# A change to a kernel

A Trainium2 kernel in raw Bass. Each change is traced through the code before it is run; then its result is given, and at the end why.

## The inputs

From the reference program:

~~~python
D_MODEL = 1024
BATCH = 1
SEQ = 256
DEPTH = 2
CTX_LEN = 256
GRID_W = 64
RET_HEADS = 4
RET_DK = 128
RET_DV = 128
RET_W = RET_HEADS * RET_DV
RET_CHUNK = 128
NA_HEADS = 8
NA_DH = 64
NA_W = NA_HEADS * NA_DH
NA_WIN_ROWS = 8
NA_WIN_COLS = 16
NA_ROW_BLOCK = 8
GQA_HEADS = 8
GQA_KV_HEADS = 2
GQA_DH = 64
GQA_W = GQA_HEADS * GQA_DH
GQA_KV_W = GQA_KV_HEADS * GQA_DH
Q_BLOCK = 128
ROPE_THETA = 10000.0
EPS = 1e-6
N_BRANCH = 3
IN_SPLITS = (RET_W, RET_W, RET_W, RET_W, NA_W, NA_W, NA_W, NA_W, GQA_W, GQA_KV_W, GQA_KV_W, GQA_W, N_BRANCH * D_MODEL)
IN_COLS = 4 * RET_W + 4 * NA_W + 2 * GQA_W + 2 * GQA_KV_W + N_BRANCH * D_MODEL
N_MIXERS = 2
N_A = (DEPTH + 1) // 2
N_B = DEPTH // 2
D_FF = 2816
LRU_WIDTH = D_MODEL
LRU_HEADS = 16
LRU_HEAD_DIM = LRU_WIDTH // LRU_HEADS
LRU_C = 8.0
CONV_WIDTH = 4
SG_WIDTH = D_MODEL
SG_HEADS = 8
SG_HEAD_DIM = SG_WIDTH // SG_HEADS
CHUNK = 128
NORM_EPS = 1e-6
_drawn_inputs = setup_inputs
def setup_inputs(seed=0):
    out = dict(first_inputs(seed))
    for name, value in second_inputs(seed + 1).items():
        if name != "x":
            out[name + "_2"] = value
    return out
def setup_inputs(seed=0):
    import zlib
    import numpy as np
    out = dict(_drawn_inputs(seed))
    spreads = {}
    factors = {'norm_w': 2.894,
     'ret_gn_w': 5.487,
     'na_rpb': 8.0,
     'q_norm_w': 8.0,
     'k_norm_w': 8.0,
     'rec_gate_a_b_2': 60.81,
     'rec_gate_x_b_2': 32.919,
     'sg_v_norm_2': 3.601}
    for name, (base, spread) in spreads.items():
        noise = np.random.default_rng([zlib.crc32(name.encode()), seed]).standard_normal(out[name].shape)
        drawn = base * np.exp(spread * noise) if base else spread * noise
        out[name] = jnp.asarray(drawn.astype(out[name].dtype))
    for name, factor in factors.items():
        out[name] = (out[name] * factor).astype(out[name].dtype)
    return out
~~~

## The kernel

This version passes the check below. Parts that the changes do not touch are left out, as marked.

~~~python
from contextlib import ExitStack
import numpy as np
import concourse.bass as bass
from concourse import mybir
F32 = mybir.dt.float32
F32R = mybir.dt.float32r
ALU = mybir.AluOpType
ACT = mybir.ActivationFunctionType
AX_X = mybir.AxisListType.X
P = 128
D = 1024
KC = D // P
SEQ = 256
BOTH = 2 * SEQ
DEPTH = 2
GRID_W = 64
# ... lines 17 to 21 left out
RAW = 6
# ... lines 23 to 25 left out
IN_AT = dict(zip(
    "rq rk rv rg nq nk nv ng gq gk gv gg mg".split(),
# ... lines 28 to 41 stand in the diff
            found = [tile] + ada[:count]
            del ada[:count]
# ... lines 44 to 67 stand in the diff
                out += [("ffn_g", layer, f, i), ("ffn_u", layer, f, i)]
            out += [("ffn_o", layer, f, r) for r in range(FC)]
# ... lines 70 to 75 left out
TILES = tile_order()
NT = len(TILES)
SPLIT_TILES = [t for t, tile in enumerate(TILES) if tile[0] != "ada"]
# ... lines 79 to 98 left out
        elif kind in ("gq", "gg"):
            out[t] = column_tile(a["w_in"][layer], IN_AT[kind] + GQA_COLS[n])
        elif kind in IN_AT:
# ... lines 102 to 104 left out
        elif kind in ("w_na_o", "w_ret_o"):
# ... lines 106 to 108 left out
        elif kind in ("ffn_g", "ffn_u"):
# ... lines 110 to 131 left out
PARAMS = [("c", 8), ("c_ctx", 8), ("ada_b", 48), ("norm_w", 16), ("ret_gn_w", 8), ("q_norm_w", 2), ("k_norm_w", 2),
# ... lines 133 to 135 left out
PARAM_AT = dict(zip([n for n, _ in PARAMS], np.cumsum([0] + [w for _, w in PARAMS]).tolist()))
# ... lines 137 to 180 left out
class Step:
    def __init__(self, kind, n, rows=None, m_spread=None, spread=None, chunks=None, first=None, last=None,
                 units=None, how=None, add_n=None, at=None, b=None, base=None, before=None, bias=None, blocks=None,
                 bn_at=None, br=None, branch=None, c=None, cols=None, dc=None, evac=None, f=None,
                 first_half=None, g=None, gate=None, h=None, half_n=None, hp=None, j=None, job=None, k=None,
                 key_at=None, keys=None, layer=None, live=None, m=None, m_n=None, mixer=None, norm=None,
                 o_use=None, outs=None, part=None, s_use=None, slot=None, src=None, t=None,
                 t_use=None, t_uses=None, tile=None, turn=None, u=None, up=None, what=None, out=None):
        self.kind, self.n = kind, n
        self.rows, self.m_spread, self.spread = rows, m_spread, spread
        self.chunks, self.first, self.last, self.units, self.how = chunks, first, last, units, how
        self.add_n, self.at, self.b, self.base = add_n, at, b, base
        self.before, self.bias, self.blocks, self.bn_at = before, bias, blocks, bn_at
        self.br, self.branch, self.c, self.cols = br, branch, c, cols
        self.dc, self.evac, self.f, self.first_half = dc, evac, f, first_half
        self.g, self.gate, self.h, self.half_n = g, gate, h, half_n
        self.hp, self.j, self.job, self.k = hp, j, job, k
        self.key_at, self.keys, self.layer, self.live = key_at, keys, layer, live
        self.m, self.m_n, self.mixer, self.norm = m, m_n, mixer, norm
        self.o_use, self.outs, self.part, self.s_use = o_use, outs, part, s_use
        self.slot, self.src, self.t = slot, src, t
        self.t_use, self.t_uses, self.tile, self.turn = t_use, t_uses, tile, turn
        self.u, self.up, self.what, self.out = u, up, what, out
class Schedule:
    def __init__(self):
        self.steps = []
# ... lines 207 to 211 left out
        self.hold = True
        self.half = 0
# ... lines 214 to 220 stand in the diff
        n = self.counts.get(kind, 0)
        self.counts[kind] = n + 1
        return n
    def use(self, bank):
        n = self.uses.get(bank, 0)
        self.uses[bank] = n + 1
        return n
    def add(self, kind, **fields):
        step = Step(kind=kind, n=self.count(kind), **fields)
        self.steps.append(step)
        return step
# ... lines 232 to 237 left out
    def flush(self):
        self.steps += self.lagged
        self.lagged = []
    def split_ahead(self, t):
        if self.hold:
            return
        done = t - sum(tile[0] == "ada" for tile in TILES[:t])
        while self.split_n < min(NS, done + self.ahead + 1):
            n = SPLIT_TILES[self.split_n]
            since = sum(tile[0] != "ada" for tile in TILES[max(n - RAW + 1, 0):t])
            if n >= RAW and not since and self.split_n > done:
                break
            self.add("split", t=n)
            self.split_n += 1
    def fill(self, slots=1):
        for _ in range(slots):
# ... lines 254 to 260 left out
    def later(self, parts, add_step):
        self.due.append([parts, add_step])
# ... lines 263 to 300 left out
    def close_pair(self):
# ... lines 302 to 304 left out
        self.split_ahead(self.tile - 1)
# ... lines 306 to 311 stand in the diff
                   first_half=first_half, half_n=self.count("half") if first_half else None, **fields)
        base = 0 if blocks == KC else 4 * self.half
# ... lines 314 to 319 stand in the diff
        for part in (parts if blocks == KC else (2, 2)):
            self.add("product", job=job, at=at, part=part, base=base)
            at += part
# ... lines 323 to 332 stand in the diff
    groups = []
    first = {"h": h_norm}
    def src():
        return dict(src="h", norm=first.pop("h", None))
    def proj(what, n):
        return s.product(what, n=n, **src())
    def key(name, g, job=None):
        g.k_job = s_add_evac(job or proj(name, BOTH), "key", g)
    def value(name, g, job=None, wait=2, bank="M"):
        job = job or proj(name, BOTH)
        g.v_evac = s.add_after_split("value_rows", job=job, g=g)
        def turn():
            use = s.use(bank)
            g.v_turn = s.add("value_turn", evac=g.v_evac, g=g, m=use if bank == "M" else None,
                             t_use=use if bank == "T" else None)
        s.later(wait, turn)
# ... lines 349 to 353 left out
        job = proj(name, live)
# ... lines 355 to 362 left out
    def softmax_units(g):
# ... lines 364 to 391 left out
        after = dict(zip(units, units[1:] + [None]))
# ... lines 393 to 402 left out
        slots = [lambda: scores(units[0]), rest, lambda: s.add("scale_probs", u=units[0])]
# ... lines 404 to 416 left out
    def retention_units(g):
        def slot(j):
            def run():
# ... lines 420 to 438 left out
    for c in range(4):
        g = new_group("na", c)
        g.bias = s.bias.pop(c) if c in s.bias else s.add("bias", layer=layer, c=c)
# ... lines 442 to 451 left out
        if layer == 0 and c == 0:
# ... lines 453 to 477 stand in the diff
    def merge(branch, q, last_out):
        br = ("na", "ret", "gqa").index(branch)
        mg = []
# ... lines 481 to 488 stand in the diff
            job = s.product(f"w_{branch}_o", n=live, src=f"o_{branch}", blocks=4, norm=None, parts=None,
                            outs=last_out)
            st = s.add("merge", job=job, dc=dc, br=br, gate=mg[i], cols=live,
                       add_n=s.count("add") if br else None, m_n=s.count("m") if br == 2 else None)
            merged["mg"][dc % 2] = st
    na = [g for g in groups if g.branch == "na"]
# ... lines 495 to 499 left out
    def norm_job(name, g, what, n):
        job = proj(name, n)
# ... lines 502 to 506 left out
        def spread(st):
            st.spread = s.add("head_spread", norm=st, g=g, what=what, cols=n, m=s.use("M"))
            s.later(1, lambda: rotate(st))
        def rotate(st):
            rot = s.add("rotate", norm=st, g=g, what=what, m=s.use("M"))
            if what == "key":
                g.k_rot = rot
            else:
# ... lines 515 to 532 stand in the diff
        s.background = [rest] * (5 if layer else 3) * (c == 0) + softmax_units(g)
        if c == 3:
            merge("ret", 3, ret[-1])
    gqa = [g for g in groups if g.branch == "gqa"]
# ... lines 537 to 543 left out
    if layer:
# ... lines 545 to 547 left out
        for dc in range(KC):
# ... lines 549 to 553 left out
            if dc >= 3:
                norm_part(s, norm, dc - 3)
        return norm
    norm = new_norm(s, live)
    for dc in range(KC):
        job = s.product("w_out", n=live, src="m", norm=None)
        up = s.add("gated_residual", job=job, dc=dc, layer=layer, cols=live)
# ... lines 561 to 582 stand in the diff
    if norm.part is None:
        norm.m, norm.part = s.use("M"), 0
    s.add("norm_part", norm=norm, at=i)
def norm_mean(s, norm):
# ... lines 587 to 593 left out
def square(s, norm, k, chunks, up, after_split=False):
    add = s.add_after_split if after_split else s.add
# ... lines 596 to 600 left out
    st = add("square", norm=norm, k=k, blocks=chunks, up=up, first=i == 0, last=last, slot=i % 2,
             before=norm.units[i - 2] if i >= 3 and not on_pe else None, outs=None,
             add_n=s.count("sq_add") if summed else None)
# ... lines 604 to 620 left out
    st = s.add("normed", norm=norm, k=k, h=s.count("h") if split else None)
    if split:
        st.how = shift_by(norm, k)
        st.at = s.count("shift_" + st.how)
# ... lines 625 to 637 left out
    norm.how, norm.layer = "ada", 0
# ... lines 639 to 680 left out
    for layer in range(DEPTH):
# ... lines 682 to 693 left out
    for layer in range(DEPTH):
# ... lines 695 to 710 left out
    ffn = s.add("ffn", t=s.tile, norm=norm, job=s.uses["G"], s_use=s.uses["S"])
    s.tile += 2 * FC
    s.split_n += 2 * FC + 1
    after = new_norm(s, SEQ, how, weight, adds)
# ... lines 715 to 745 left out
        job = s.product("rec_r", n=SEQ, src="h", norm=None, bank="S" if n == 3 else "G")
# ... lines 747 to 750 left out
        job = s.product("rec_y", n=SEQ, src="h", norm=None)
# ... lines 752 to 754 left out
        for _ in range(3):
# ... lines 756 to 842 left out
    after = new_norm(s, SEQ, "h", weight, "dve")
# ... lines 844 to 865 left out
        job = s.product("sg_v", n=SEQ, src="h", norm=None, bank="S" if n == 3 else "G")
        s.add("sg_v", job=job, c=n, norm=norm)
        up = s.add_after_split("sg_gelu", c=n)
        square(s, vnorm, n, 1, up, after_split=True)
# ... lines 870 to 872 left out
        job = s.product("sg_u", n=SEQ, src="h", norm=None)
# ... lines 874 to 894 left out
def block_kernel(nc, weights, first, params, consts, tokens, rpb, gate_a, gate_x, spatial, spatial_b, out):
    schedule = build_schedule()
    steps = schedule.steps
    ctx = ExitStack()
    with ctx:
        def sb(name, shape, dt=F32, stack=None):
            return (stack or ctx).enter_context(nc.sbuf_tensor(name, shape, dt))
        def sem(name):
            return ctx.enter_context(nc.semaphore(name))
# ... lines 904 to 906 left out
        raw = sb("raw", [P, RAW, D], stack=ring)
# ... lines 908 to 914 left out
        c_silu = sb("c_silu", [P, KC, 32])
        ada = sb("ada", [P, DEPTH, 24, 2])
# ... lines 917 to 926 left out
        square = sb("square", [P, 2, BOTH])
# ... lines 928 to 936 left out
        def hb(name, shape, dt=F32, stack=None):
            return sb(name, shape, dt, stack or hybrid)
# ... lines 939 to 944 left out
        bias = hb("bias", [P, 2, 2, 6 * GRID_W])
# ... lines 946 to 964 left out
        m_hi = hb("m_hi", [P, KC, BOTH], F32R, attention)
        m_lo = hb("m_lo", [P, KC, BOTH], F32R, attention)
        attention.close()
        early = hb("early", [P, 10, D], stack=attention)
        attention.close()
        hb("reserved", [P, 8 * BOTH + 4 * BOTH + 2 * BOTH + BOTH + 4 * BOTH + 12 * P])
# ... lines 971 to 982 stand in the diff
        mean_var = hb("mean_var", [P, 4, 2])
        ret_rs = hb("ret_rs", [P, 4])
        hybrid.close()
        branch_sum = square
# ... lines 987 to 1014 left out
        bank = [ctx.enter_context(nc.psum_tensor(f"bank{i}", [P, 512], F32)) for i in range(8)]
        G, S, T, O, M = bank[0:2], bank[2:4], bank[4:6], bank[6], bank[7]
        raw_landed = [sem(f"raw_landed{i}") for i in range(RAW)]
        g_free = [sem("g_free0"), sem("g_free1")]
        s_free = [sem("s_free0"), sem("s_free1")]
        t_free = [sem("t_free0"), sem("t_free1")]
# ... lines 1021 to 1023 left out
        tile_used = sem("tile_used")
        half_used = sem("half_used")
        s_full = sem("s_full")
        t_full = sem("t_full")
# ... lines 1028 to 1036 left out
        tok_landed = [sem(f"tok_landed{i}") for i in range(4)]
        c_zero = sem("c_zero")
# ... lines 1039 to 1044 stand in the diff
        prescaled = sem("prescaled")
        shifted = sem("shifted")
        set_up_dve = sem("set_up_dve")
        set_up_act = sem("set_up_act")
# ... lines 1049 to 1055 left out
        h_lo_ready = sem("h_lo_ready")
# ... lines 1057 to 1186 left out
        Q_SCALE = {"na": DH ** -0.5, "ret": 1.0}
        K_SCALE = {"na": 1.0, "ret": float(np.float32(P) ** np.float32(-0.5))}
        DECAY = 3 * P
        out_bank = [M, T[0], T[1], O]
        s_jobs = [st.job for st in steps if st.kind == "product" and st.at == 0 and st.job.s_use is not None]
# ... lines 1192 to 1198 stand in the diff
            for i in (0, 1, 3):
                sp.dma_start(x[:, 2 * i:2 * i + 2, :], tokens[:, 2 * i:2 * i + 2, :]).then_inc(tok_landed[i], 16)
            for k in range(KC):
                for c in range(2):
                    sp.dma_start(first_tiles[2 * k + c], first[2 * k + c, :, :]).then_inc(first_landed[k], 16)
                if k == 0:
                    for t in range(2):
                        sp.dma_start(raw[:, t, :], weights[t, :, :]).then_inc(raw_landed[t], 16)
            for t in range(2, RAW):
                sp.dma_start(raw[:, t, :], weights[t, :, :]).then_inc(raw_landed[t], 16)
            sp.dma_start(con[:, EARLY:], consts[:, EARLY:]).then_inc(tab_landed, 16)
            full = NT // RAW
            with sp.Fori(0, full - 1) as r:
                for i in range(RAW):
                    sp.wait_ge(tile_used, r * RAW + (i + 1))
                    sp.dma_start(raw[:, i, :], weights[r * RAW + (RAW + i), :, :]).then_inc(raw_landed[i], 16)
            for t in range(full * RAW, NT):
                sp.wait_ge(tile_used, t - RAW + 1)
                sp.dma_start(raw[:, t % RAW, :], weights[t, :, :]).then_inc(raw_landed[t % RAW], 16)
# ... lines 1218 to 1220 left out
            sp.wait_ge(cols_stored, 16 * KC // 2)
        @block.gpsimd
# ... lines 1223 to 1228 stand in the diff
            def bias_step(st):
                slot = st.c % 2
                if reader[slot] is not None:
# ... lines 1232 to 1239 stand in the diff
                if st.n == 0:
                    pool.wait_ge(h_lo_ready, KC)
# ... lines 1242 to 1247 stand in the diff
                fwd, bwd, cross, cross_b = (decay_s[:, i, :] for i in range(4))
                pool.affine_select(out=fwd, in_=fwd, compare_op=ALU.is_ge, fill=0.0, base=-P,
# ... lines 1250 to 1255 left out
            def ret_out_step(st):
# ... lines 1257 to 1260 left out
            def rotate_step(st):
# ... lines 1262 to 1264 left out
            def merge_step(st):
# ... lines 1266 to 1269 left out
                pool.tensor_tensor(v, v, branch_sum[:, st.dc % 2, 0:st.cols], ALU.add).then_inc(added, 1)
# ... lines 1271 to 1274 left out
            def norm_mean_step(st):
                pool.wait_ge(set_up_pool, 2)
                row_rstd_of(st.norm.m, st.norm.cols // P)
            def head_norm_step(st):
                row_rstd_of(st.m, 2 * st.cols // P)
            def square_step(st):
# ... lines 1281 to 1287 left out
            def ffn_step(st):
# ... lines 1289 to 1292 left out
                def scale(i, r=None):
# ... lines 1294 to 1310 left out
            def mixer_parameters(st):
                if st.n % 2:
                    return
                pool.wait_ge(h_lo_ready, st.norm.chunks[KC - 1].h + 1)
# ... lines 1315 to 1322 left out
                else:
# ... lines 1324 to 1330 stand in the diff
                if st.kind == "scores" and st.u.bias:
                    reader[st.u.g.c % 2] = 2 * st.u.bias_n + 1
                if st.kind in run:
                    run[st.kind](st)
        @block.scalar
        def _(act):
# ... lines 1337 to 1341 left out
            nc.scalar.activation(c_silu[:, :, 0], P_("c"), ACT.Silu).then_inc(set_up_act, 1)
            nc.scalar.activation(c_silu[:, :, 1], P_("c_ctx"), ACT.Silu).then_inc(set_up_act, 1)
# ... lines 1344 to 1346 left out
            def split(t):
                if t >= NT:
                    return
                act.wait_ge(raw_landed[t % RAW], 16 * (t // RAW + 1))
                n = SPLIT_NO[t]
# ... lines 1352 to 1357 stand in the diff
                act.wait_ge(set_up_act, 4)
                nc.scalar.activation(lam[:, 1, :], lam[:, 0, :], ACT.Exp, scale=-1.0).then_inc(set_up_act, 1)
                act.wait_ge(set_up_act, 5)
                act.wait_ge(set_up_dve, 1)
                nc.scalar.activation(lam[:, 0, :], lam[:, 1, :], ACT.Ln, bias=lam[:, 2, 0:1]).then_inc(set_up_act, 1)
            def square_step(st):
# ... lines 1364 to 1381 left out
            def normed_step(st):
# ... lines 1383 to 1387 left out
                if norm.layer:
                    act.wait_ge(ada_set, sections[1, 0])
                for j in range(2):
                    at = slice(SEQ * j, SEQ * j + SEQ)
                    ins = nc.scalar.activation((m if st.how == "act" else h_hi)[:, k, at], m[:, k, at], ACT.Identity,
                                               bias=ada[:, norm.layer, k, j:j + 1],
                                               scale=1.0 if st.how == "mult" else ada_a[:, k, j:j + 1])
# ... lines 1395 to 1399 left out
                nc.scalar.activation(h_hi[:, k, :], m[:, k, :], ACT.Copy).then_inc(h_hi_ready, 1)
            def evacuate_step(st):
                g, n = st.g, st.job.cols
                act.wait_ge(*complete(st.job))
                dst = g_buf(g, "q" if st.what == "query" else "k")
                scale = (Q_SCALE if st.what == "query" else K_SCALE)[g.branch]
                nc.scalar.activation(dst[:, 0, 0:n], G[st.job.n % 2][:, 0:n], ACT.Copy, scale=scale)\
                    .then_inc(qk_hi, 1)
            def rotate_step(st):
                dst, n = g_buf(st.g, "k" if st.what == "key" else "q"), st.norm.cols
                act.wait_ge(rot_sum, st.n + 1)
                nc.scalar.activation(dst[:, 0, 0:n], head_out[:, st.n % 2, 0:n], ACT.Copy).then_inc(rot_hi, 1)
# ... lines 1412 to 1516 left out
            def conv_step_act(st):
# ... lines 1518 to 1521 left out
                nc.scalar.activation(r_conv[:, c, :], r_pad[:, c, 0:SEQ], ACT.Identity, bias=par[:, b:b + 1],
                                     scale=par[:, at:at + 1]).then_inc(conv_tap, 1)
# ... lines 1524 to 1532 left out
            def rec_root_step(st):
                act.wait_ge(root_in, st.c + 1)
                v = th[:, 2 * st.c:2 * st.c + 2, :]
                nc.scalar.activation(v, v, ACT.Sqrt, scale=-1.0).then_inc(root_out, 1)
# ... lines 1537 to 1541 left out
            def rec_high_step(st):
                act.wait_ge(mix_ready, st.c + 1)
                nc.scalar.activation(mix_hi[:, 2 * st.c:2 * st.c + 2, :], mix_t[:, :, :], ACT.Copy).then_inc(mix_hi_ready, 1)
            def mix_split(c, n):
                act.wait_ge(mix_ready, n + 1)
                nc.scalar.activation(mix_hi[:, c, :], mix_t[:, n % 2, :], ACT.Copy).then_inc(mix_hi_ready, 1)
# ... lines 1548 to 1555 left out
            def sg_turn_step(st):
                act.wait_ge(t_full, st.t_use + 1)
                nc.scalar.activation(sg_vt[:, st.c % 2, :], T[st.t_use % 2][:, 0:SEQ], ACT.Copy)\
                    .then_inc(t_free[st.t_use % 2], 1)
            def sg_mix_step(st):
                mix_split(st.c, KC // 2 + st.n)
            run = {"split": split_step, "square": square_step, "set_up": set_up_step, "split_high": split_step,
                   "normed": normed_step, "weigh": weigh_step, "evacuate": evacuate_step, "value_rows": value_rows_step,
                   "gate": gate_step, "merge_gate": merge_gate_step, "merge": merge_step, "scores": scores_step,
                   "turn_probs": turn_probs_step, "turn_high": turn_high_step, "decay": decay_step,
                   "head_evacuate": head_evacuate_step, "rotate": rotate_step, "ffn": ffn_step,
                   "rec_gates": rec_gates_step, "split_x": split_x_step, "rec_decay": rec_decay_step, "rec_square": rec_square_step, "rec_root": rec_root_step,
                   "conv": conv_step_act, "rec_gelu": rec_gelu_step, "rec_high": rec_high_step, "sg_gelu": sg_gelu_step, "sg_u_gelu": sg_u_gelu_step, "sg_turn": sg_turn_step,
                   "sg_mix": sg_mix_step}
            for st in steps:
                if st.kind in run:
                    run[st.kind](st)
        @block.vector
        def _(dve):
# ... lines 1575 to 1581 left out
            def set_up_rest_step(st):
                if st.at == 0:
                    dve.wait_ge(set_up_act, 3)
# ... lines 1585 to 1591 left out
                dve.wait_ge(set_up_act, 6)
# ... lines 1593 to 1617 left out
            def ada_pair_step(st):
# ... lines 1619 to 1626 left out
                dve.tensor_copy(pair_rows(k), T[k % 2][:, 0:SEQ]).then_inc(pair_copied, 1)
            def ada_pair_turn_step(st):
                k = st.k
                dve.wait_ge(pair_turned, k + 1)
                if k:
                    dve.wait_ge(ada_set, k)
                else:
                    dve.wait_ge(par_landed, 16)
                at, nw = PARAM_AT["ada_b"], PARAM_AT["norm_w"] + k
                b = par[:, at:at + 2 * KC].rearrange("p (c k) -> p c k", c=2)[:, :, k].unsqueeze(2).to_broadcast([P, 2, 2])
                dst = ada[:, 0, 0:2 * KC, :].rearrange("p (c k) j -> p c k j", c=2)[:, :, k, :]
                dve.tensor_tensor(dst, T[k % 2][:, SEQ:SEQ + 4].rearrange("p (c j) -> p c j", c=2), b, ALU.add)\
                    .then_inc(ada_set, 1)
                dve.wait_ge(ada_set, k + 1)
# ... lines 1641 to 1656 stand in the diff
                dve.wait_ge(ada_set, sections[st.layer, 1])
                for j in range(2):
                    dve.scalar_tensor_tensor(out=ada_a[:, :, j], in0=ada[:, st.layer, KC:2 * KC, j], scalar=1.0,
                                             in1=par[:, at:at + KC], op0=ALU.add, op1=ALU.mult).then_inc(a_ready, 1)
            def norm_mean_step(st):
# ... lines 1662 to 1703 left out
            def split_x_step(st):
# ... lines 1705 to 1707 left out
                dve.scalar_tensor_tensor(out=h_low[:, k, :], in0=x[:, k, 0:SEQ], scalar=norm_weight(st.norm, k),
                                         in1=h_hi[:, k, 0:SEQ].bitcast(F32), op0=ALU.mult, op1=ALU.subtract)\
                    .then_inc(h_lo_ready, 1)
# ... lines 1711 to 2041 left out
            def spatial_weights_step(st):
                for i in range(2):
                    dve.wait_ge(t_full, st.t_uses[i] + 1)
                    dve.tensor_copy(ws_t[:, 4 * i:4 * i + 4, :],
                                    T[st.t_uses[i] % 2][:, :].rearrange("p (h d) -> p h d", h=4))\
                        .then_inc(t_free[st.t_uses[i] % 2], 1)
            def sg_mix_step(st):
# ... lines 2049 to 2059 left out
                dve.wait_ge(u_ready, c + 1)
                dve.tensor_tensor(mix_t[:, c % 2, :], mix_t[:, c % 2, :], sg_u[:, c, :], ALU.mult)\
# ... lines 2062 to 2068 stand in the diff
                   "fold_weights": fold_weights_step,
                   "evacuate": evacuate_step, "scores": scores_step,
                   "scale_probs": scale_probs_step, "turn_out": turn_out_step, "turn_low": turn_low_step, "ret_scores": ret_scores_step,
                   "ret_out": ret_out_step, "ret_norm": ret_norm_step, "head_norm": head_norm_step,
                   "head_spread": head_spread_step, "rotate": rotate_step, "ffn": ffn_step,
# ... lines 2074 to 2080 left out
        def _(pe):
# ... lines 2082 to 2088 left out
            def high_half(bank, t, j, both, start, stop):
                at = slice(P * j, P * j + P)
                return nc.tensor.matmul(bank[:, :], w_hi[:, SPLIT_NO[t] % SPLIT, at], both, start=start, stop=stop,
                                        skip_group_check=True)
            def low_half(bank, t, j, hi, stop):
                at = slice(P * j, P * j + P)
                return nc.tensor.matmul(bank[:, 0:SEQ], w_lo[:, t % RAW, at], hi, start=False, stop=stop,
                                        skip_group_check=True)
            def product_step(st):
                job = st.job
                n = job.cols
                dst = bank_of(job)[:, 0:n]
# ... lines 2101 to 2109 left out
                for i in range(st.at, st.at + st.part):
                    if job.src == "h":
                        if job.norm:
                            pe.wait_ge(h_lo_ready, job.norm.chunks[i].h + 1)
# ... lines 2114 to 2118 left out
                            pe.wait_ge(m_lo_ready, m_waited[0])
                        hi, lo = m_hi[:, i, 0:n], m_lo[:, i, 0:n]
# ... lines 2121 to 2129 stand in the diff
                        pe.wait_ge(set_up_busy, 1)
                    ones = w_hi[:, SPLIT - 1, 0:BOTH]
                    for _ in range(st.part):
                        nc.tensor.matmul(G[0][:, :], ones[:, 0:P], ones, start=True, stop=True)
                    return
# ... lines 2135 to 2154 stand in the diff
                    pe.wait_ge(set_up_act, 2)
                pe.wait_ge(first_landed[k], 32)
                if k >= 2:
                    pe.wait_ge(ada_set, k - 1)
# ... lines 2159 to 2164 left out
            def ada_pair_turn_step(st):
# ... lines 2166 to 2176 left out
            def norm_mean_step(st):
# ... lines 2178 to 2182 left out
            def sums(norm, u, start, stop):
                c = norm.cols
                if norm.add_n == "fold":
                    for b in range(c // P):
                        ins = nc.tensor.matmul(M[:, 2 * b:2 * b + 2], square_of(u)[:, P * b:P * b + P],
                                               fold_cols[:, u.k, :], start=start and b == 0, stop=stop,
                                               skip_group_check=True)
# ... lines 2190 to 2196 left out
            def norm_part_step(st):
# ... lines 2198 to 2407 left out
            def row_block(tile, c, dcs):
                for dc in dcs:
                    dst = out_bank[dc // 2][:, SEQ * (dc % 2):SEQ * (dc % 2) + SEQ]
# ... lines 2411 to 2415 left out
            def row_down_step(st):
# ... lines 2417 to 2419 left out
                if st.last:
                    ins.then_inc(tile_used, 1)
            def row_last_step(st):
# ... lines 2423 to 2428 left out
                for dc in (0, 2):
                    row_block(b, KC - 1, (dc, dc + 1)).then_inc(bank_full, 1)
                row_block(a, KC - 2, (4, 5))
                row_block(b, KC - 1, (4, 5)).then_inc(bank_full, 1)
                row_block(a, KC - 2, (6, 7)).then_inc(tile_used, 1)
                row_block(b, KC - 1, (6, 7)).then_inc(tile_used, 1)
            def spatial_weights_step(st):
                pe.wait_ge(ws_cut, 1)
                pe.wait_ge(down_added, 3 * KC)
                for i in range(2):
                    u = st.t_uses[i]
                    pe.wait_ge(t_free[u % 2], u // 2)
                    for h in range(4):
                        ins = nc.tensor.transpose(T[u % 2][:, P * h:P * h + P], ws[:, 4 * i + h, :], ident)
                    ins.then_inc(t_full, 1)
            def sg_turn_step(st):
                pe.wait_ge(v_normed, st.c + 1)
                pe.wait_ge(t_free[st.t_use % 2], st.t_use // 2)
# ... lines 2447 to 2449 left out
                ins.then_inc(t_full, 1)
            def sg_mix_step(st):
                pe.wait_ge(*t_out(st.turn.t_use))
                pe.wait_ge(s_free[st.s_use % 2], st.s_use // 2)
                for b in range(2):
# ... lines 2455 to 2461 stand in the diff
                   "head_spread": head_spread_step, "rotate": rotate_step, "ffn": ffn_step, "down": down_step, "rec_gates": rec_gates_step,
                   "row_down": row_down_step, "row_last": row_last_step, "spatial_weights": spatial_weights_step, "sg_turn": sg_turn_step, "sg_mix": sg_mix_step}
            for st in steps:
                if st.kind in run:
                    run[st.kind](st)
def kernel(**inputs):
# ... lines 2468 to 2484 left out
    args = [nc.dram_tensor(f"in_{n}", v.shape, F32, kind="ExternalInput").ap() for n, v in arrays.items()]
    args.append(nc.dram_tensor("out", (P, KC, SEQ), F32, kind="ExternalOutput").ap())
# ... lines 2487 to 2489 left out
~~~

## The check

Each version is built for the chip and then run in the instruction-level simulator with its race detector on. The run must end, and the outputs must be finite and agree with the reference within bounds. A version can fail by a data race, a semaphore race, a deadlock, NaN or inf, wrong values, a read of memory that it has not written, or a refusal by the build. The simulator fills memory that was never written with NaN and refuses most reads of bytes that still belong to an earlier tile.

## Change 1, to the kernel above

~~~diff
--- before.py
+++ after.py
@@ -28,14 +28,14 @@
     np.cumsum([0, 512, 512, 512, 512, 512, 512, 512, 512, 512, 128, 128, 512]).tolist(),
 ))
 GQA_COLS = [np.r_[DH * c:DH * c + DH, DH * (c + 4):DH * (c + 4) + DH] for c in range(4)]
-ADA_BESIDE = [(0, 2), (1, 0), (1, 1)]
-ADA_LAST = (1, 2)
-ADA_SLOTS = [0] * 4 + [2, 0] * 12
+ADA = [(0, 2), (1, 0), (1, 1), (1, 2)]
+ADA_SLOTS = [0] * 4 + [2, 1, 1, 1, 1, 1, 1] * 4
+ADA_CTX = 3
 REC_TILES = [(kind, n) for kind in ("rec_r", "rec_y", "rec_o") for n in range(KC)]
 def tile_order():
     out = []
     for layer in range(DEPTH):
-        ada = [("ada", *section, k) for section in ADA_BESIDE for k in range(KC)] if layer == 0 else []
+        ada = [("ada", *section, k) for section in ADA for k in range(KC)] if layer == 0 else []
         slots = list(ADA_SLOTS) if layer == 0 else [0] * len(ADA_SLOTS)
         def beside(tile):
             count = slots.pop(0)
@@ -44,24 +44,21 @@
             return found
         for c in range(4):
             for n, name in enumerate(("nk", "nv", "nq", "ng")):
-                out.append((name, layer, c))
+                out += beside((name, layer, c))
         for h in range(4):
             for n, name in enumerate(("rk", "rv", "rq", "rg")):
                 out += beside((name, layer, h))
         for q in range(4):
-            out += beside(("mg", layer, KC + 2 * q)) + beside(("mg", layer, KC + 2 * q + 1))
-            out.append(("w_na_o", layer, q))
-        out += beside(("gk", layer, 0)) + beside(("gv", layer, 0))
+            out += [("mg", layer, KC + 2 * q), ("mg", layer, KC + 2 * q + 1), ("w_na_o", layer, q)]
+        out += [("gk", layer, 0), ("gv", layer, 0)]
         for c in range(4):
-            out += beside(("gq", layer, c)) + beside(("gg", layer, c)) if c == 0 else [("gq", layer, c), ("gg", layer, c)]
+            out += [("gq", layer, c), ("gg", layer, c)]
             for q in {0: [], 1: [0], 2: [1], 3: [2, 3]}[c]:
                 out += [("mg", layer, 2 * q), ("mg", layer, 2 * q + 1), ("w_ret_o", layer, q)]
         for q in range(4):
             out += [("mg", layer, 2 * KC + 2 * q), ("mg", layer, 2 * KC + 2 * q + 1), ("w_gqa_o", layer, q)]
         for n in range(KC):
             out.append(("w_out", layer, n))
-            if layer == 0 and n % 2:
-                out += [("ada", *ADA_LAST, k) for k in (n - 1, n)]
     for layer in range(DEPTH):
         for f in (0, 1):
             for i in range(FC):
@@ -214,7 +211,6 @@
         self.background = []
         self.due = []
         self.lagged = []
-        self.section = None
         self.bias = {}
         self.bn = 0
     def count(self, kind):
@@ -306,6 +302,9 @@
     def product(self, what, src, n, blocks=KC, parts=(3, 3, 2), bank="G", **fields):
         kind = TILES[self.tile][0]
         assert kind == what, (kind, what, self.tile)
+        beside = []
+        while blocks == KC and self.tile + len(beside) + 1 < NT and TILES[self.tile + len(beside) + 1][0] == "ada":
+            beside.append(self.tile + len(beside) + 1)
         first_half = blocks < KC and self.half == 0
         job = Step(kind="job", n=self.use("G") if bank == "G" else None,
                    s_use=self.use("S") if bank == "S" else None, tile=self.tile, src=src, cols=n, blocks=blocks, what=what,
@@ -314,6 +313,7 @@
         if base == 0:
             self.split_ahead(self.tile)
         self.flush()
+        job.u = [self.ada_sum(t) for t in beside]
         at = 0
         if self.hold:
             parts = (2, 3, 3)
@@ -323,10 +323,19 @@
             self.part_done()
             self.fill()
         if blocks == KC:
-            self.tile += 1
+            self.tile += 1 + len(beside)
         else:
             self.tile, self.half = self.tile + self.half, 1 - self.half
+        for st in job.u:
+            if st.k == KC - 1:
+                self.later(3, lambda st=st: self.ada_fold(st.c))
         return job
+    def ada_sum(self, t):
+        _, layer, c, k = TILES[t]
+        return self.add("ada_sum", tile=t, c=ADA.index((layer, c)), k=k)
+    def ada_fold(self, section):
+        u = self.add("ada_fold", c=section, t_use=self.use("T"))
+        self.later(1, lambda: self.add("ada_turn", u=u, layer=ADA[section][0], c=ADA[section][1]))
 def schedule_layer(s, layer, h_norm, first_jobs=None):
     live = BOTH if layer == 0 else SEQ
     blocks = live // P
@@ -453,25 +462,14 @@
             s.add("set_up")
         s.drain()
         s.background = softmax_units(g)
-    ada = [(section, k) for section in ADA_BESIDE for k in range(KC)] if layer == 0 else []
-    slots = list(ADA_SLOTS) if ada else [0] * len(ADA_SLOTS)
-    def ada_tiles():
-        count = slots.pop(0)
-        for section, k in ada[:count]:
-            ada_tile(s, section, k)
-        del ada[:count]
     for h in range(4):
         g = new_group("ret", h)
         if h == 0:
             g.decay = s.add("decay", g=g)
         key("rk", g)
-        ada_tiles()
         value("rv", g)
-        ada_tiles()
         query("rq", g)
-        ada_tiles()
         gate("rg", g)
-        ada_tiles()
         s.drain()
         s.background = retention_units(g)
     merged = {"mg": [None, None]}
@@ -481,8 +479,6 @@
         for dc in (2 * q, 2 * q + 1):
             job = proj("mg", live)
             mg.append(s.add_after_split("merge_gate", job=job, slot=dc % 2, before=merged["mg"][dc % 2], cols=live))
-            if branch == "na":
-                ada_tiles()
         if branch == "gqa":
             s.drain()
         for i, dc in enumerate((2 * q, 2 * q + 1)):
@@ -515,18 +511,12 @@
                 g.q_rot = rot
         s.later(2 if not layer or what == "query" and g.c == 0 else 1 if what == "key" else 3, norm)
     norm_job("gk", kv, "key", BOTH)
-    ada_tiles()
     value("gv", kv, wait=2 if layer else 3, bank="T" if layer else "M")
-    ada_tiles()
     for c in range(4):
         g = new_group("gqa", c)
         g.kv = kv
         norm_job("gq", g, "query", live)
-        if c == 0:
-            ada_tiles()
         gate("gg", g)
-        if c == 0:
-            ada_tiles()
         for q in {0: [], 1: [0], 2: [1], 3: [2]}[c]:
             merge("ret", q, ret[-1])
         s.drain()
@@ -561,22 +551,7 @@
         square(s, norm, dc, 1, up, after_split=True)
         if dc == KC - 1:
             norm_part(s, norm, 0)
-        if layer == 0 and dc % 2:
-            for k in (dc - 1, dc):
-                ada_tile(s, ADA_LAST, k)
     return norm
-def ada_tile(s, section, k):
-    if k == 0:
-        s.section = Step("section", s.count("section"), layer=section[0], c=section[1], t_use=s.use("T"))
-    s.flush()
-    if section != ADA_LAST or k < KC - 2:
-        s.split_ahead(s.tile)
-    s.add("ada_tile", tile=s.tile, u=s.section, k=k)
-    s.tile += 1
-    if k == KC - 1:
-        done = s.section
-        done.tile = s.tile - 1
-        s.later(1, lambda: s.add("ada_turn", u=done))
 def new_norm(s, cols, how=None, weight=None, adds="pool"):
     return Step("norm", s.count("norm"), cols=cols, how=how, layer=weight, units=[], chunks=[], add_n=adds)
 def norm_part(s, norm, i):
@@ -971,12 +946,11 @@
         first_tiles = [early[:, i, :] for i in range(10)]
         half_tanh, head_sq = scaled[:, 0, :], scaled[:, 1, :]
         merge_tanh = hb("merge_tanh", [P, 2, BOTH])
-        turned_m = merge_tanh[:, 0, 0:SEQ]
-        turned_b = bias[:, 0, 0, 0:SEQ]
         work = hb("work", [P, 4, BOTH])
         probs, probs_t = work[:, 0:2, :], work[:, 2:4, :]
         first_tiles += [early_o[:, i, :] for i in range(4)]
         first_tiles += [work[:, 2 * i:2 * i + 2, :].rearrange("p a b -> p (a b)") for i in range(2)]
+        pick = hb("pick", [P, 64])
         abs_dif = hb("abs_dif", [P, 3 * P])
         row_stat = hb("row_stat", [P, 3, 4])
         bn = hb("bn", [P, 4, 6])
@@ -1039,6 +1013,11 @@
         strip_set = sem("strip_set")
         pair_full = sem("pair_full")
         pair_copied = sem("pair_copied")
+        pick_set = sem("pick_set")
+        ada_x = sem("ada_x")
+        ada_ctx = sem("ada_ctx")
+        ada_added = sem("ada_added")
+        ada_summed = sem("ada_summed")
         pair_turned = sem("pair_turned")
         ada_set = sem("ada_set")
         set_up_busy = sem("set_up_busy")
@@ -1192,7 +1171,14 @@
         r_jobs = [st.job for st in steps if st.kind == "conv_in"]
         y_jobs = [st.job for st in steps if st.kind == "rec_y"]
         v_jobs = [st.job for st in steps if st.kind == "sg_v"]
-        sections = {(st.u.layer, st.u.c): KC + st.n + 1 for st in steps if st.kind == "ada_turn"}
+        sections = {(st.layer, st.c): KC + st.n + 1 for st in steps if st.kind == "ada_turn"}
+        def ada_sums(section, cond):
+            at = 4 * (section % 2) + 2 * cond
+            return m[:, at:at + 2, :].rearrange("p a b -> p (a b)")
+        def ada_product(st):
+            return (merge_tanh, branch_sum)[ctx_adds(st) % 2][:, :, :].rearrange("p a b -> p (a b)")
+        def ctx_adds(st):
+            return (KC - 1) * st.c + st.k - 1
         block = ctx.enter_context(nc.Block())
         @block.sync
         def _(sp):
@@ -1223,6 +1209,9 @@
         def _(pool):
             pool.memset(w_hi[:, SPLIT - 1, 0:BOTH].bitcast(F32), 1.0).then_inc(set_up_busy, 1)
             pool.memset(c_silu[:, :, :], 0.0).then_inc(c_zero, 1)
+            pool.memset(pick[:, :], 0.0).then_inc(pick_set, 1)
+            pool.wait_ge(pick_set, 1)
+            pool.memset(pick[:, 31:32], 1.0).then_inc(pick_set, 1)
             pool.memset(eps[:, :], EPS).then_inc(set_up_pool, 1)
             pool.memset(neg_half[:, :], -0.5).then_inc(set_up_pool, 1)
             reader = [None, None]
@@ -1232,8 +1221,6 @@
                     pool.wait_ge(biased, reader[slot] + 1)
                 if st.n == 0:
                     pool.wait_ge(first_landed[KC - 1], 32)
-                if st.layer and st.c < 2:
-                    pool.wait_ge(ada_set, sections[1, 1])
                 pool.dma_start(bias[:, slot, :, :], rpb[st.layer, st.c]).then_inc(bias_landed[slot], 16)
                 pool.wait_ge(tab_landed, 16)
                 pool.wait_ge(bias_landed[slot], 16 * (st.n // 2 + 1))
@@ -1242,6 +1229,14 @@
                 b = bias[:, slot, :, :].rearrange("p h (r c) -> p (h r) c", r=6)
                 window = C_("window").unsqueeze(1).to_broadcast([P, 12, GRID_W])
                 pool.tensor_tensor(b, b, window, ALU.add).then_inc(bias_ready, 1)
+            def ada_sum_step(st):
+                if st.c >= ADA_CTX or st.k == 0:
+                    return
+                pool.wait_ge(ada_ctx, st.n + 1)
+                if ctx_adds(st):
+                    pool.wait_ge(ada_added, ctx_adds(st))
+                v = ada_sums(st.c, 1)
+                pool.tensor_tensor(v, v, ada_product(st), ALU.add).then_inc(ada_added, 1)
             def decay_step(st):
                 n = st.n
                 pool.wait_ge(decay_exp, 4 * n + 4)
@@ -1324,7 +1319,7 @@
                     pool.dma_start(ws[:, :, :], spatial.rearrange("h p q -> p h q")).then_inc(mix_landed, 16)
                     rows = spatial_b.rearrange("h p -> (h p)").partition_broadcast(P)
                     pool.dma_start(ws_b[:, :, :].rearrange("p h q -> p (h q)"), rows).then_inc(mix_landed, 16)
-            run = {"square": square_step, "norm_mean": norm_mean_step, "head_norm": head_norm_step, "bias": bias_step, "decay": decay_step, "ret_out": ret_out_step,
+            run = {"square": square_step, "norm_mean": norm_mean_step, "head_norm": head_norm_step, "bias": bias_step, "ada_sum": ada_sum_step, "decay": decay_step, "ret_out": ret_out_step,
                    "rotate": rotate_step, "merge": merge_step,
                    "ffn": ffn_step}
             for st in steps:
@@ -1352,6 +1347,19 @@
                 if n >= SPLIT:
                     act.wait_ge(tile_used, SPLIT_TILES[n - SPLIT] + 1)
                 nc.scalar.activation(w_hi[:, n % SPLIT, :], raw[:, t % RAW, :], ACT.Copy).then_inc(hi_ready, 1)
+            def ada_sum_step(st):
+                if st.c >= ADA_CTX:
+                    return
+                if st.n == 0:
+                    act.wait_ge(h_lo_ready, KC)
+                    act.wait_ge(set_up_act, 2)
+                if st.k == 0 and st.c >= 2:
+                    act.wait_ge(ada_summed, st.c - 1)
+                if st.k and ctx_adds(st) >= 2:
+                    act.wait_ge(ada_added, ctx_adds(st) - 1)
+                act.wait_ge(raw_landed[st.tile % RAW], 16 * (st.tile // RAW + 1))
+                dst = ada_product(st) if st.k else ada_sums(st.c, 1)
+                nc.scalar.activation(dst, raw[:, st.tile % RAW, :], ACT.Copy, scale=c_silu[:, st.k, 1:2]).then_inc(ada_ctx, 1)
             def set_up_step(st):
                 nc.scalar.activation(log_g[:, 0, :], P_("decay"), ACT.Exp).then_inc(set_up_act, 1)
                 nc.scalar.activation(lam[:, 0, :], P_("rec_lambda"), ACT.Abs).then_inc(set_up_act, 1)
@@ -1641,16 +1649,30 @@
                 dve.scalar_tensor_tensor(out=ada_a[:, k, :], in0=ada[:, 0, KC + k, :], scalar=1.0,
                                          in1=par[:, nw:nw + 1].to_broadcast([P, 2]), op0=ALU.add, op1=ALU.mult)\
                     .then_inc(a_ready, 1)
+            def ada_sum_step(st):
+                c = c_silu[:, st.k, 0:1]
+                tile, v = raw[:, st.tile % RAW, :], ada_sums(st.c, 0)
+                if st.n == 0:
+                    dve.wait_ge(h_lo_ready, KC)
+                    dve.wait_ge(set_up_act, 2)
+                if st.k == 0 and st.c >= 2:
+                    dve.wait_ge(ada_set, KC + st.c - 1)
+                dve.wait_ge(raw_landed[st.tile % RAW], 16 * (st.tile // RAW + 1))
+                if st.k == 0:
+                    dve.tensor_scalar(v, tile, c, None, ALU.mult).then_inc(ada_x, 1)
+                    return
+                dve.wait_ge(ada_x, st.n)
+                dve.scalar_tensor_tensor(out=v, in0=tile, scalar=c, in1=v, op0=ALU.mult, op1=ALU.add).then_inc(ada_x, 1)
             def ada_turn_step(st):
                 u = st.u
-                at = PARAM_AT["ada_b"] + 24 * u.layer + KC * u.c
-                dve.wait_ge(tile_used, u.tile + 1)
+                at = PARAM_AT["ada_b"] + 24 * st.layer + KC * st.c
+                dve.wait_ge(ada_summed, u.n + 1)
                 dve.wait_ge(ada_set, KC + st.n)
-                turned = turned_m if (u.layer, u.c) == ADA_LAST else turned_b
+                turned = ada_sums(u.c, 0)[:, 0:SEQ]
                 dve.transpose(turned, T[u.t_use % 2][:, 0:SEQ]).then_inc(t_free[u.t_use % 2], 1)
                 dve.wait_ge(*t_out(u.t_use))
                 b = par[:, at:at + KC].unsqueeze(2).to_broadcast([P, KC, 2])
-                dve.tensor_tensor(ada[:, u.layer, KC * u.c:KC * u.c + KC, :],
+                dve.tensor_tensor(ada[:, st.layer, KC * st.c:KC * st.c + KC, :],
                                   turned.rearrange("p (k q) -> p k q", k=KC)[:, :, 0:2], b, ALU.add).then_inc(ada_set, 1)
             def ada_scale_step(st):
                 at = PARAM_AT["norm_w"] + KC * st.layer
@@ -2062,7 +2084,7 @@
                     .then_inc(mix_ready, 1)
                 mix_low(c, KC // 2 + st.n)
             run = {"split": lambda st: split(st.t), "split_low": lambda st: split(st.t), "add_square": add_square_step, "set_up_rest": set_up_rest_step, "prescale": prescale_step,
-                   "ada_pair": ada_pair_step, "ada_pair_turn": ada_pair_turn_step, "ada_turn": ada_turn_step, "ada_scale": ada_scale_step, "norm_mean": norm_mean_step,
+                   "ada_pair": ada_pair_step, "ada_pair_turn": ada_pair_turn_step, "ada_sum": ada_sum_step, "ada_turn": ada_turn_step, "ada_scale": ada_scale_step, "norm_mean": norm_mean_step,
                    "norm_spread": norm_spread_step, "normed": normed_step, "result": result_step, "value_turn": value_turn_step,
                    "split_x": split_x_step, "rec_y": rec_y_step, "sg_v": sg_v_step, "sg_u": sg_u_step,
                    "bank_residual": bank_residual_step, "down_residual": down_residual_step, "gate": gate_step, "merge": merge_step, "gated_residual": gated_residual_step,
@@ -2121,9 +2143,12 @@
                     else:
                         o = o_of(job.src[2:])
                         hi, lo = o_hi[o][:, i, 0:n], o_lo[o][:, i, 0:n]
+                    if i == KC - 1 and job.u:
+                        pe.wait_ge(ada_x, job.u[-1].n + 1)
+                        pe.wait_ge(ada_ctx, min(job.u[-1].n + 1, ADA_CTX * KC))
                     ins = three(dst, (job.tile, st.base + i), hi, lo, start=(i == 0), stop=(i == job.blocks - 1))
                 if st.at + st.part == job.blocks:
-                    ins.then_inc(half_used if job.first_half else tile_used, 1)
+                    ins.then_inc(half_used if job.first_half else tile_used, 1 + len(job.u or []))
             def busy_step(st):
                 if st.job is None:
                     if st.n == 0:
@@ -2135,20 +2160,23 @@
                 pe.wait_ge(g_free[st.job % 2], st.job // 2)
                 for _ in range(st.part):
                     nc.tensor.matmul(G[st.job % 2][:, 0:P], ident, ident, start=True, stop=True)
-            def ada_tile_step(st):
-                u, k = st.u, st.k
-                if k == 0:
-                    pe.wait_ge(set_up_act, 2)
-                    if u.t_use >= 2:
-                        pe.wait_ge(t_free[u.t_use % 2], u.t_use // 2)
-                pe.wait_ge(raw_landed[st.tile % RAW], 16 * (st.tile // RAW + 1))
-                columns = raw[:, st.tile % RAW, :].rearrange("p (k g q) -> p g k q", k=KC, g=4)
-                for g in range(4):
-                    ins = nc.tensor.matmul(T[u.t_use % 2][32 * g:32 * g + 32, 0:SEQ], c_silu[:, k, :], columns[:, g, :, :],
-                                           start=(k == 0), stop=(k == KC - 1), skip_group_check=True)
-                    if g == 0 and k == KC - 1:
-                        ins.then_inc(t_full, 1)
-                ins.then_inc(tile_used, 1)
+            def ada_fold_step(st):
+                conds = 2 if st.c < ADA_CTX else 1
+                pe.wait_ge(pick_set, 2)
+                pe.wait_ge(ada_x, KC * (st.c + 1))
+                if conds == 2:
+                    pe.wait_ge(ada_added, (KC - 1) * (st.c + 1))
+                if st.t_use >= 2:
+                    pe.wait_ge(t_free[st.t_use % 2], st.t_use // 2)
+                for j in range(conds):
+                    columns = ada_sums(st.c, j).rearrange("p (k g q) -> p g k q", k=KC, g=4)
+                    for g in range(4):
+                        ins = nc.tensor.matmul(T[st.t_use % 2][32 * g:32 * g + 32, 0:SEQ], pick[:, 31 - j:63 - j],
+                                               columns[:, g, :, :], start=(j == 0), stop=(j == conds - 1),
+                                               skip_group_check=True)
+                        if g == 0 and j == conds - 1:
+                            ins.then_inc(t_full, 1)
+                ins.then_inc(ada_summed, 1)
             def ada_pair_step(st):
                 k = st.k
                 if k == 0:
@@ -2455,7 +2483,7 @@
                     ins = nc.tensor.matmul(S[st.s_use % 2][:, P * b:P * b + P], sg_vt[:, st.c % 2, P * b:P * b + P],
                                            ws_t[:, st.c, :], start=True, stop=True)
                 ins.then_inc(s_full, 1)
-            run = {"product": product_step, "busy": busy_step, "ada_pair": ada_pair_step, "ada_pair_turn": ada_pair_turn_step, "ada_tile": ada_tile_step, "norm_part": norm_part_step, "norm_mean": norm_mean_step,
+            run = {"product": product_step, "busy": busy_step, "ada_pair": ada_pair_step, "ada_pair_turn": ada_pair_turn_step, "ada_fold": ada_fold_step, "norm_part": norm_part_step, "norm_mean": norm_mean_step,
                    "norm_spread": norm_spread_step, "value_turn": value_turn_step, "scores": scores_step,
                    "turn_probs": turn_probs_step, "values": values_step, "turn_out": turn_out_step,
                    "ret_scores": ret_scores_step, "ret_out": ret_out_step, "head_norm": head_norm_step,
~~~

### Trace

1. The hunks in order.
- Tile order: `ADA` has four sections. `ADA_SLOTS` is spread over the na and ret tiles of layer 0, and the ada tiles beside mg, gk, gv, gq, gg and w_out go.
- `product`: collects `beside`, sets `job.u`, and adds `ada_sum`, `ada_fold` and `ada_turn`. `ada_tile` and `section` are removed.
- Memory: `turned_m` and `turned_b` go; `pick` [P, 64] comes.
- Semaphores: `pick_set`, `ada_x`, `ada_ctx`, `ada_added`, `ada_summed` are new.
- Helpers: `ada_sums` is four pairs of rows of `m`; `ada_product` alternates `merge_tanh` and `branch_sum` (which is `square`).
- Pool: memsets of `pick`, loss of the bias wait on `ada_set`, and an `ada_sum_step` that adds.
- ACT: context products. DVE: x sums and a changed turn.
- PE: waits before the last block, `tile_used` by 1 + len, and `ada_fold_step` in place of `ada_tile_step`.

2. Do the slots consume exactly 32 tiles? `[0] * 4 + [2,1,1,1,1,1,1] * 4` has 32 entries summing to 4 × 8 = 32. `beside` is called 16 times for na and 16 for ret, so 32 times. Section 0 takes slots 4 to 10, section 1 slots 11 to 17, section 2 slots 18 to 24, section 3 slots 25 to 31. The last ada tile follows `("rg", 0, 3)`. Layer 1 has 32 zeros. NT is unchanged, and `self.tile += 1 + len(beside)` walks the same list.

3. Can the ring of six slots deadlock? Take product t with ada tiles t+1 and t+2. DVE and ACT wait for `raw_landed` of t+2, so SP needs `tile_used` >= t-3, meaning tile t-4 is used. Every tile below t belongs to an earlier product, which released itself and its ada tiles with `1 + len(job.u or [])`. The splits come earlier in ACT's order. One for tile n beyond the current one is issued only with `since` > 0, a non-ada tile between n-RAW and t, so tile n-RAW has been released by an earlier product. The current tile's own split needs t-6. No wait points forward.

4. Can SP overwrite an ada tile still being read? PE waits `ada_x` >= last n + 1 and `ada_ctx` >= min(n+1, 24) before block 7, and the increment sits on a later matmul. For n=0,1 in the first job both thresholds are 2. For n=23 both are 24. For n=31 it is 32 and 24, since ACT returns for c >= 3. Both readers are covered. The increment is 2 or 3 where the skill overview says compute semaphores increment by 1. The language's `then_inc` takes an amount, and only `>=` waits use `tile_used`. A refusal by the builder is a small remaining risk.

5. Is `m` free when the sums start? At n == 0 both DVE and ACT wait `h_lo_ready` >= KC, which follows the last reads of `m` for the low halves, and those need the high halves. `c_silu` is covered by `set_up_act` >= 2. Section 0 writes rows 0-1 (x) and 2-3 (context), section 1 rows 4-5 and 6-7, section 2 rows 0-3 again, section 3 rows 4-5.

6. Reuse at section 2. DVE waits `ada_set` >= KC+1, so turn 0 has finished reading `turned` in row 0. ACT waits `ada_summed` >= 1, so fold 0 has read rows 2-3. Section 3 on DVE waits KC+2, which is turn 1. Fold 0 is due three parts after slot 10, its turn one part later, well before slot 18, so the turn stands earlier in DVE's queue.

7. The product double buffer. `ctx_adds` is 7c + k - 1: c=0,k=1 gives 0 in `merge_tanh`, k=2 gives 1 in `branch_sum`, k=3 gives 2 and waits `ada_added` >= 1, so add 0 is done reading. At c=1,k=1 it is 7 and waits 6, so add 5 in the same buffer is done. At c=2,k=7 it is 20 and waits 19. Pool waits `ada_ctx` >= n+1, which also covers ACT's k=0 write, and `ada_added` >= its own index, which orders its read-modify-writes as SBUF dependencies between Pool instructions need.

8. Does the first na `merge_gate` overwrite `merge_tanh` under Pool's add 20? Fold 2 waits `ada_added` >= 21 on PE, and it is scheduled after slot 24 (rk of head 2), far before any mg product. ACT's merge gate waits for its mg product, later in PE's order. The chain closes. `branch_sum` is next written for the ret merge, later still. Whether a left-out retention line uses `square` is not visible.

9. Can a merge overwrite `m` under section 3? Fold 3 comes three parts after rg of head 3, i.e. with the first mg product, and turn 3 one part later. Both precede the first `w_na_o` product and its merge. Rows 4 and 5 are touched at q = 2, and DVE has by then waited `ada_summed` >= 4. Rows 0-3 were read by fold 2, awaited by turn 2.

10. The fold. `pick[:, 31:63]` has its one in column 0, `pick[:, 30:62]` in column 1. Output rows 0 and 1 of each 32-row group hold the two conditions, the rest are zeros. j=0 starts each quadrant, j=1 adds; the four quadrants' bits are independent by the PSUM page. Section 3 leaves row 1 zero, so the layer-1 context gate is only its bias; layer 1 has `live` = SEQ, so that gate is not read. Moving operands are 8 × 32 = 256 columns, as in the removed code.

11. T bank counts. `t_full` rises once per fold at g == 0; the DVE turn waits `ada_summed` instead, set on the last matmul, and matmuls complete in order. The transpose raises `t_free` once. `use("T")` is taken when the fold is added, so use order equals queue order. Four writes by column tiles share row range 0-127, so no row-tile conflict arises.

12. Turn layout: block k's row r lands at column 32k + r on partition 32g + q; `[:, :, 0:2]` with K=8 selects it. `sections` now reads `st.layer, st.c`, which `ada_turn` carries; turn n equals section index, so `ada_set` thresholds are KC+1 to KC+4.

13. Removed waits. The bias wait guarded `turned_b` in `bias`, and nothing writes there any more. `pick` is zeroed, waited on, then set; PE waits 2. Both memsets are Pool writes in SBUF. It adds 256 bytes per partition; the total cannot be formed from the printed lines.

14. Operands. ACT Copy takes a [P,1] scale, which the ScalarE page allows. The DVE two-input step has both SBUF inputs at partition 0, and RAW on `v` is guarded by `ada_x` >= n. Pool touches SBUF only.

15. No fault followed from the printed lines. The riskiest new access is ACT's and Pool's use of `merge_tanh` and `square` as scratch; before the merges it is closed by `pe.wait_ge(ada_added, (KC - 1) * (st.c + 1))`. The rest of the risk lies in left-out users of `m` or `square` and in the space total. The forecast is a pass.

Verdict before the run: it passes the check (chance of passing: 80 in 100).

### Result

The version deadlocked.

~~~text
DeadlockException: Deadlock detected!
simulate(): machine quiescent with 25 timeline(s) still parked — deadlock:
  core 0 I-177: parked on SemWait { wait: SyncWait { sync_type: semaphore, id: 146, ant_name: Some("ada_ctx"), wait_mode: sem_ge_imm, wait_value: Some(2), wait_reg: None }, receive_overhead_ns: 35 }
  core 0 I-20386: parked on SemWait { wait: SyncWait { sync_type: semaphore, id: 116, ant_name: Some("tile_used"), wait_mode: sem_ge_reg, wait_value: None, wait_reg: Some("SP_tmp_125") }, receive_overhead_ns: 0 }
  core 0 I-4158: parked on SemWait { wait: SyncWait { sync_type: semaphore, id: 185, ant_name: Some("qk_hi"), wait_mode: sem_ge_imm, wait_value: Some(3), wait_reg: None }, receive_overhead_ns: 7 }
  core 0 I-8800: parked on SemWait { wait: SyncWait { sync_type: semaphore, id: 146, ant_name: Some("ada_ctx"), wait_mode: sem_ge_imm, wait_value: Some(2), wait_reg: None }, receive_overhead_ns: 29 }
  core 0 I-880: parked on SemWait { wait: SyncWait { sync_type: semaphore, id: 116, ant_name: Some("tile_used"), wait_mode: sem_ge_imm, wait_value: Some(5), wait_reg: None }, receive_overhead_ns: 8 }
[cut]
~~~

## Trying a fix

PE (product of tile 4) and Pool (`ada_sum` 1) are the parties that can wait for `ada_ctx` >= 2; SP and one more wait want `tile_used`, the latter 5. The report is cut. Tiles 0 to 3 have released four counts. Tile 4 is `nk` of group 1 with ada tiles 5 and 6, so its product releases the fifth only after ACT's `ada_sum` 1. The wait for 5 is likely ACT's in `split`, `SPLIT_TILES[n - SPLIT] + 1` with entry 4. In `product`, `split_ahead(self.tile)` and `flush` stand before the added `job.u = [self.ada_sum(t) for t in beside]`. ACT thus waits for the product that waits for ACT. Trace step 3 checked only the raw ring. The sums have to enter every queue before the splits; moving that one line covers all products with ada tiles.

~~~diff
--- before.py
+++ after.py
@@ -311,8 +311,8 @@
                    first_half=first_half, half_n=self.count("half") if first_half else None, **fields)
         base = 0 if blocks == KC else 4 * self.half
+        job.u = [self.ada_sum(t) for t in beside]
         if base == 0:
             self.split_ahead(self.tile)
         self.flush()
-        job.u = [self.ada_sum(t) for t in beside]
         at = 0
         if self.hold:
~~~

With the sums first, ACT raises `ada_ctx` to 2 before it can park on `tile_used` >= 5. The sums need raw tiles up to t+2, hence tile t-4 released by an earlier product, and folds queued several products before. No count or space changes. The risks are a split queued with an earlier product that already waits for this one, since ACT's split step is left out, and a race on `m` or `square` hidden by the deadlock. Chance of passing: 66 in 100.

The patched version deadlocked.

~~~text
DeadlockException: Deadlock detected!
simulate(): machine quiescent with 25 timeline(s) still parked — deadlock:
  core 0 I-177: parked on SemWait { wait: SyncWait { sync_type: semaphore, id: 146, ant_name: Some("ada_ctx"), wait_mode: sem_ge_imm, wait_value: Some(2), wait_reg: None }, receive_overhead_ns: 35 }
  core 0 I-179: parked on DeviceAcquire { device: Engine { engine: Pool, component: WAIT_STAGE }, role: OTHER, parts: DeviceParts { mask: 65535, mode: 0 } }
  core 0 I-20386: parked on SemWait { wait: SyncWait { sync_type: semaphore, id: 116, ant_name: Some("tile_used"), wait_mode: sem_ge_reg, wait_value: None, wait_reg: Some("SP_tmp_125") }, receive_overhead_ns: 0 }
  core 0 I-4161: parked on SemWait { wait: SyncWait { sync_type: semaphore, id: 185, ant_name: Some("qk_hi"), wait_mode: sem_ge_imm, wait_value: Some(3), wait_reg: None }, receive_overhead_ns: 7 }
[cut]
~~~

### A second try, on top of the first

The first try's cause was wrong: with the sums queued first, Pool still waits for `ada_ctx` >= 2 and DVE for `qk_hi` >= 3; the report is cut. `ada_ctx` has one source, the `then_inc(ada_ctx, 1)` in ACT's `ada_sum_step`. The change wrote that function but entered `"ada_sum"` only in the `run` tables of Pool and DVE; ACT's table, printed outside the diff, lacks it, and its loop skips each kind not listed. The count stays 0, so PE never ends the product of tile 4. The wait for `tile_used` >= 5 is then likely ACT's evacuation of that product, and `qk_hi` 3 is what it would raise. The repair must run the function on ACT. The other new kinds, `ada_fold` on PE and `ada_turn` on DVE, are listed. The reordering is withdrawn.

~~~diff
--- before.py
+++ after.py
@@ -311,8 +311,8 @@
                    first_half=first_half, half_n=self.count("half") if first_half else None, **fields)
         base = 0 if blocks == KC else 4 * self.half
-        job.u = [self.ada_sum(t) for t in beside]
         if base == 0:
             self.split_ahead(self.tile)
         self.flush()
+        job.u = [self.ada_sum(t) for t in beside]
         at = 0
         if self.hold:
@@ -1568,5 +1568,5 @@
             def sg_mix_step(st):
                 mix_split(st.c, KC // 2 + st.n)
-            run = {"split": split_step, "square": square_step, "set_up": set_up_step, "split_high": split_step,
+            run = {"split": split_step, "square": square_step, "set_up": set_up_step, "split_high": split_step, "ada_sum": ada_sum_step,
                    "normed": normed_step, "weigh": weigh_step, "evacuate": evacuate_step, "value_rows": value_rows_step,
                    "gate": gate_step, "merge_gate": merge_gate_step, "merge": merge_step, "scores": scores_step,
~~~

ACT now raises `ada_ctx` once for each of the 24 context tiles, which meets Pool's n + 1 and PE's cap of `ADA_CTX * KC`. Pool's 21 adds meet fold 2's threshold. No semaphore or space is added. ACT's writes to `m`, `merge_tanh` and `square` run for the first time, so a race with a left-out user of those buffers, or a left-out split wait, could now show. The printed waits cover the reuse, which favours a pass. Chance of passing: 77 in 100.

The patched version passed the check.

The pass confirms that ACT's missing table entry was the fault. The entry cures it: the context sums are now computed, nothing of the change is given up, and the reordering is withdrawn. The patched version was not run on a chip. The first try's wait in `split`, resting on a left-out step and limit, was a guess, and its run refuted "ACT raises `ada_ctx` to 2". The last run passed with the old order, so "The sums have to enter every queue before the splits" was false as well. The second try's "other new kinds" is wrong for `ada_turn`, which existed before.

## Why change 1 failed

The rule comes from the code: Pool, ACT, DVE and PE each run only the kinds in their own `run` table, `if st.kind in run:` passes over the rest in silence, and a `wait_ge` for a value above 0 that no executed increment feeds cannot pass. Before the change the ada tiles had one handler, `ada_tile_step` on PE, and it was listed. The Trainium skill's page on debugging hangs names unsatisfiable semaphore waits as a cause, so a chip would hang as well (not run).

The trace in hindsight. Step 1 listed "ACT: context products", and no later step asked whether they are issued. Steps 4 to 7 worked out ACT's waits and thresholds as if the function ran. Step 3 closed with "No wait points forward"; it examined the ring of tiles but not whether each awaited semaphore gets any increment. As an answer to whether the ring can deadlock, that was false. Step 8's order of waits holds, but the chain is never completed in this version, since Pool stops before its first add and `ada_added` never rises. Step 15's "No fault followed from the printed lines" was false as well, because the missing entry is visible in them.

The diff itself showed the gap. It adds `"ada_sum": ada_sum_step` to the Pool table and to the DVE table, and replaces `ada_tile` by `ada_fold` in PE's, but has no hunk for ACT's table. Going through the four tables for the new kind would have found it.

The first try looked for a bad order instead and repeated the omission: it took ACT's `ada_sum` for a step that runs. That the hang stayed after the reordering was the hint that no order could supply the count.

The slot counts of step 2, the buffer indices of step 7 and the section thresholds of step 12 recount correctly. They describe the patched version, with the entry added.

To carry over. When a change adds a step kind to a kernel that dispatches through one table per engine and skips unknown kinds, check that each engine for which a handler is written lists it in its own table. For each new semaphore, trace the increment to a function that is actually called, and do so before looking for a cycle in the order of the waits.
